# A change to a kernel

A Trainium2 kernel in Tile for eight cores. Each change is traced through the code before it is run; then its result is given, and at the end why.

## The inputs

From the reference program:

~~~python
D_MODEL = 2048
BATCH = 1
SEQ = 256
DEPTH = 1
D_MIX = D_MODEL
CONV_W = D_MIX // 2
CONV_GROUPS = 16
GLA_HEADS = 4
GLA_DV = D_MIX - CONV_W
HEAD_V = GLA_DV // GLA_HEADS
GLA_DK = GLA_DV // 2
HEAD_K = GLA_DK // GLA_HEADS
GATE_RANK = 16
GATE_TAU = 16
CHUNK = 64
CONV_K = 3
D_FF = 5632
EPS = 1e-6
D_IN = 3 * CONV_W + 2 * GLA_DK + 2 * GLA_DV + GATE_RANK
kernel_name = "hybrid_conv_gla_convffn_adaln"
_drawn_inputs = setup_float32
def setup_float32(seed: int = 0) -> dict:
    key = jax.random.key(0)
    ks = jax.random.split(key, 20)
    n = jax.random.normal
    f = jnp.float32
    L = DEPTH
    return {
        "x": n(ks[0], (BATCH, SEQ, D_MODEL), f),
        "c": n(ks[1], (BATCH, D_MODEL), f),
        "w_mod": n(ks[2], (L, D_MODEL, 6 * D_MODEL), f) * (0.5 * D_MODEL ** -0.5),
        "b_mod": 0.01 * n(ks[3], (L, 6 * D_MODEL), f),
        "mix_pre_w": 1.0 + 0.05 * n(ks[4], (L, D_MODEL), f),
        "mix_post_w": 1.0 + 0.05 * n(ks[5], (L, D_MODEL), f),
        "w_in": n(ks[6], (L, D_MODEL, D_IN), f) * D_MODEL ** -0.5,
        "conv_w": n(ks[7], (L, CONV_K, CONV_W), f) * CONV_K ** -0.5,
        "gate_w2": n(ks[8], (L, GATE_RANK, GLA_DK), f) * GATE_RANK ** -0.5,
        "gate_b": 0.01 * n(ks[9], (L, GLA_DK), f),
        "gla_norm_w": 1.0 + 0.05 * n(ks[10], (L, HEAD_V), f),
        "w_out": n(ks[11], (L, D_MIX, D_MODEL), f) * D_MIX ** -0.5,
        "ffn_pre_w": 1.0 + 0.05 * n(ks[12], (L, D_MODEL), f),
        "ffn_post_w": 1.0 + 0.05 * n(ks[13], (L, D_MODEL), f),
        "w_up": n(ks[14], (L, D_MODEL, 2 * D_FF), f) * D_MODEL ** -0.5,
        "ffn_conv_w": n(ks[15], (L, CONV_K, 2 * D_FF), f) * CONV_K ** -0.5,
        "w_down": n(ks[16], (L, D_FF, D_MODEL), f) * D_FF ** -0.5,
    }
def setup_float32(seed=0):
    import zlib
    import numpy as np
    out = dict(_drawn_inputs(seed))
    spreads = {}
    factors = {'b_mod': 3.431,
     'mix_post_w': 3.486,
     'gate_b': 8.0,
     'gla_norm_w': 7.809,
     'ffn_pre_w': 2.985,
     'ffn_post_w': 3.92}
    for name, (base, spread) in spreads.items():
        noise = np.random.default_rng([zlib.crc32(name.encode()), seed]).standard_normal(out[name].shape)
        drawn = base * np.exp(spread * noise) if base else spread * noise
        out[name] = __import__('jax').numpy.asarray(drawn.astype(out[name].dtype))
    for name, factor in factors.items():
        out[name] = (out[name] * factor).astype(out[name].dtype)
    return out
def setup_inputs():
    return {k: jnp.asarray(v).astype(jnp.bfloat16) for k, v in setup_float32(0).items()}
~~~

## The kernel

This version passes the check below.

~~~python
import numpy as np
import ml_dtypes
import concourse.bass as bass
import concourse.tile as tile
from concourse import mybir
BF = mybir.dt.bfloat16
F32 = mybir.dt.float32
ALU = mybir.AluOpType
ACTF = mybir.ActivationFunctionType
EPS = 1e-6
D = 2048
DFF = 5632
GROUPS = [list(range(8))]
QK_SCALE = 128.0 ** -0.5
def input_shard_spec():
    return {
        "w_out": (None, ("core_a", "core_b", "hbm"), None),
        "w_down": (None, ("core_a", "core_b", "hbm"), None),
    }
def _level_masks():
    j = np.arange(128)[:, None]
    i = np.arange(128)[None, :]
    m = np.zeros((128, 8, 128), np.float32)
    for l in range(7):
        b = 1 << l
        m[:, l + 1, :] = (i // (2 * b) == j // (2 * b)) & ((i // b) % 2 == 1) & ((j // b) % 2 == 0)
    m[:, 0, :] = i == j
    return (m * QK_SCALE).astype(ml_dtypes.bfloat16)
def kernel(tc, ins, outs):
    nc = tc.nc
    out = outs[0]
    V, S, P, G = nc.vector, nc.scalar, nc.tensor, nc.gpsimd
    ET = mybir.EngineType
    ident_d = nc.inline_tensor(np.eye(128, dtype=ml_dtypes.bfloat16), "ident")
    masks_d = nc.inline_tensor(_level_masks(), "lvmasks")
    sel = np.zeros((128, 240), np.float32)
    sel[np.arange(128), 112 + np.arange(128) % 16] = 1.0
    sel_d = nc.inline_tensor(sel.astype(ml_dtypes.bfloat16), "selsum")
    blk = (np.arange(128)[:, None] % 16 == np.arange(128)[None, :] % 16).astype(np.float32)
    blk_d = nc.inline_tensor(blk, "blkones")
    flag = np.zeros((8, 128, 1), np.int32)
    flag[4:] = 1
    flag_d = nc.inline_tensor(flag, "glaflag")
    from contextlib import ExitStack
    with ExitStack() as es:
        wp = es.enter_context(tc.tile_pool(name="wp", bufs=1))
        t8 = es.enter_context(tc.tile_pool(name="t8", bufs=3))
        cp = es.enter_context(tc.tile_pool(name="cp", bufs=1))
        mp = es.enter_context(tc.tile_pool(name="mp", bufs=2))
        rp = es.enter_context(tc.tile_pool(name="rp", bufs=1))
        ps = es.enter_context(tc.tile_pool(name="ps", bufs=4, space=bass.MemoryType.PSUM))
        mA_rx = rp.tile([128, 8, 4], F32, name="mA_rx")
        mB_rx = rp.tile([128, 8, 2], F32, name="mB_rx")
        mS_rx = rp.tile([128, 8, 4], F32, name="mS_rx")
        mC_rx = rp.tile([128, 8, 2], F32, name="mC_rx")
        y_rx = [rp.tile([128, 8, 256], BF, name=f"y_rx{i}") for i in range(2)]
        h_rx = rp.tile([128, 16, 256], BF, name="h_rx")
        f_rx = [t[:].rearrange("p a b -> p (a b)") for t in y_rx]
        hh_rx = [h_rx[:, 8 * i:8 * i + 8, :] for i in range(2)]
        shared = [mA_rx[:], mB_rx[:], mS_rx[:], mC_rx[:], h_rx[:]] + [t[:] for t in y_rx]
        cc = es.enter_context(tc.collective(replica_groups=GROUPS, shared_outs=shared, sems=16))
        sems = iter(cc.sems)
        es.enter_context(tc.manual_schedule(engines={ET.PE, ET.Activation, ET.SP, ET.DVE, ET.Pool}))
        def send(dst, src, **kw):
            sm = next(sems)
            inc = cc.remote_dma_broadcast_einops(dst, src, remote_sem=sm, **kw)
            cc.wait_inc(sm, inc, acquire=[dst])
        def allgather(dst, src):
            send(dst, src, repeat="R p f -> S p R f")
        chain = []
        DEPTH = 3
        SYNC = mybir.DependencyInfo(mybir.DependencyClass.Sync, mybir.DependencyReason.DATA)
        todo = []
        held = []
        def load(dst, src):
            todo.append((dst, src))
        def hold(inst):
            held.append(inst)
        def issue(n=1000):
            for dst, src in todo[:n]:
                i = nc.sync.dma_start(out=dst, in_=src)
                if len(chain) >= DEPTH:
                    tc.add_manual_dep(i.ins, chain[-DEPTH].ins.name, SYNC, reason="pace")
                while held:
                    tc.add_manual_dep(i.ins, held.pop().ins.name, SYNC, reason="send first")
                chain.append(i)
            del todo[:n]
        def small(dst, src):
            return nc.sync.dma_start(out=dst, in_=src)
        epsc = cp.tile([128, 1], F32, name="epsc")
        G.memset(epsc[:], EPS)
        def rsqrt(dst, src, scale=1.0):
            S.activation(dst, src, ACTF.Ln, bias=epsc[0:dst.shape[0], :], scale=scale)
            S.activation(dst, dst, ACTF.Exp, scale=-0.5)
        def bank(tag="b", bufs=None):
            return ps.tile([128, 512], F32, tag=tag, name=tag, **({"bufs": bufs} if bufs else {}))
        def joint():
            S.preload_act_table_set("natural_log_exp_and_others")
        def silu_set():
            S.preload_act_table(ACTF.Silu)
        ident = cp.tile([128, 128], BF, name="ident")
        identf = cp.tile([128, 128], F32, name="identf")
        masks = cp.tile([128, 8, 128], BF, name="masks")
        selt = cp.tile([128, 240], BF, name="selt")
        blkt = cp.tile([128, 128], F32, name="blkt")
        isgla = cp.tile([128, 1], mybir.dt.int32, name="isgla")
        crow = cp.tile([128, 16], BF, name="crow")
        cact = cp.tile([128, 16], BF, name="cact")
        browA = cp.tile([1, 512], BF, name="browA")
        browB = cp.tile([1, 4, 256], BF, name="browB")
        one1 = cp.tile([1, 1], BF, name="one1")
        onesD = cp.tile([128, 128], BF, name="onesD")
        onesH = cp.tile([128, 128], BF, name="onesH")
        vr1 = cp.tile([16, 128], BF, name="vr1")
        vrows = cp.tile([96, 128], BF, name="vrows")
        vecs = cp.tile([128, 96], F32, name="vecs")
        prew = cp.tile([128, 16], F32, name="prew")
        gw = cp.tile([32, 128], BF, name="gw")
        xown = cp.tile([32, 2048], BF, name="xown")
        alr = cp.tile([32, 256], BF, name="alr")
        act = cp.tile([128, 6, 256], BF, name="act")
        wA = wp.tile([128, 16, 512], BF, tag="mAC", name="wA")
        wB = wp.tile([128, 16, 768], BF, tag="mBwd", name="wB")
        win = wp.tile([128, 12544], BF, tag="winwg", name="win")
        wa = win[:, 0:256].rearrange("p (k f) -> p k f", f=16)
        wq = win[:, 256:2304].rearrange("p (k f) -> p k f", f=128)
        wk = win[:, 2304:4352].rearrange("p (k f) -> p k f", f=128)
        w1 = win[:, 4352:8448].rearrange("p (k f) -> p k f", f=256)
        w2 = win[:, 8448:12544].rearrange("p (k f) -> p k f", f=256)
        wout = wp.tile([128, 2, 2048], BF, name="wout")
        x_sb = t8.tile([128, 2, 2048], BF, tag="t8", name="x_sb")
        silu_set()
        xv = ins["x"][0].rearrange("(h p) d -> p h d", p=128)
        load(x_sb[:, 0, :], xv[:, 0, :])
        load(x_sb[:, 1, :], xv[:, 1, :])
        issue()
        S.dma_start(out=crow[:], in_=ins["c"][0].rearrange("(p k) -> p k", k=16))
        S.dma_start(out=ident[:], in_=ident_d[:, :])
        pid = nc.sync.partition_id()
        r4 = nc.sync.snap(pid % 4)
        isg = nc.sync.snap(pid // 4)
        offa = nc.sync.snap(r4 * (256 - 128 * isg) + isg * 3072)
        offb = nc.sync.snap(r4 * (256 - 128 * isg) + isg * (3584 - 128) + 128)
        off1 = nc.sync.snap(r4 * 256 + isg * 3072 + 1024)
        off2 = nc.sync.snap(r4 * 256 + isg * 3072 + 2048)
        mod = ins["w_mod"][0].rearrange("(p k) n -> p k n", k=16)
        bmod = ins["b_mod"]
        small(browA[:], bmod[:, bass.ds(pid * 512, 512)])
        for i in range(4):
            load(wA[:, 4 * i:4 * i + 4, :], mod[:, 4 * i:4 * i + 4, bass.ds(pid * 512, 512)])
        wi = ins["w_in"][0].rearrange("(k p) n -> p k n", p=128)
        load(wa, wi[:, :, 6144:6160])
        for w_, o_, n_ in ((wq, offa, 128), (wk, offb, 128), (w1, off1, 256), (w2, off2, 256)):
            for i in range(2):
                load(w_[:, 8 * i:8 * i + 8, :], wi[:, 8 * i:8 * i + 8, bass.ds(o_, n_)])
        for i in range(2):
            load(wout[:, i, :], ins["w_out"][0][i * 128:(i + 1) * 128, :])
        for slot, q in ((0, 0), (1, 2), (2, 1)):
            for i in range(2):
                load(wB[:, 8 * i:8 * i + 8, slot * 256:(slot + 1) * 256],
                     mod[:, 8 * i:8 * i + 8, bass.ds(pid * 256 + 4096 + 2048 * q, 256)])
        G.memset(one1[:], 1.0)
        G.memset(onesD[:], 1.0 / 2048)
        G.memset(onesH[:], 1.0 / 256)
        G.memset(alr[:], 1.0)
        G.memset(vrows[:], 0.0)
        G.memset(act[0:64, 5, :], 0.0)
        rows = lambda nm: ins[nm][0].rearrange("(t p) -> t p", p=128)
        fcw = ins["ffn_conv_w"][0]
        S.dma_start(out=vr1[:], in_=rows("mix_pre_w"))
        issue(5)
        small(gw[0:16, :], ins["gate_w2"][0][:, bass.ds(r4 * 128, 128)])
        small(gw[16:17, :], ins["gate_b"][:, bass.ds(r4 * 128, 128)])
        issue(1)
        def smalls():
            issue(3)
            small(masks[:], masks_d[:, :, :])
            small(vrows[48:50, :], rows("gla_norm_w"))
            small(vrows[50:56, :], ins["conv_w"][0][:, bass.ds(r4 * 256, 256)].rearrange("k (t p) -> k t p", p=128))
            issue(1)
            small(vrows[0:16, :], rows("mix_post_w"))
            small(vrows[16:32, :], rows("ffn_pre_w"))
            small(vrows[32:48, :], rows("ffn_post_w"))
            issue(1)
            for g in range(2):
                small(vrows[56 + 15 * g:71 + 15 * g, :],
                      fcw[:, bass.ds(pid * 704 + g * DFF, 640)].rearrange("k (t p) -> k t p", p=128))
                small(vrows[86:89, 64 * g:64 * g + 64], fcw[:, bass.ds(pid * 704 + g * DFF + 640, 64)])
            issue(1)
            small(isgla[:], flag_d[bass.ds(pid, 1), :, :].rearrange("o p f -> (o p) f"))
            small(browB[:, 0:3, :],
                  bmod[:, 4096:4096 + 6144].rearrange("o (q f) -> o q f", q=3)[:, :, bass.ds(pid * 256, 256)])
            issue(5)
            for h in range(2):
                small(xown[16 * h:16 * h + 16, :], ins["x"][0][bass.ds(pid * 16 + 128 * h, 16), :])
            issue(2)
        xn = t8.tile([128, 2, 2048], BF, tag="t8", name="xn")
        sq = t8.tile([128, 2, 2048], BF, tag="t8", name="sq")
        ssx = cp.tile([128, 2], F32, name="ssx")
        rsx = cp.tile([128, 2], F32, name="rsx")
        ssp = cp.tile([128, 2, 2], F32, name="ssp")
        XC = 1152
        for h in range(2):
            S.activation(sq[:, h, 0:XC], x_sb[:, h, 0:XC], ACTF.Square, accum_out=ssp[:, h, 0:1])
            V.scalar_tensor_tensor(sq[:, h, XC:], x_sb[:, h, XC:], 1.0, x_sb[:, h, XC:], ALU.mult, ALU.mult,
                                   accum_out=ssp[:, h, 1:2])
            V.tensor_tensor(ssx[:, h:h + 1], ssp[:, h, 0:1], ssp[:, h, 1:2], ALU.add)
            if h == 0:
                S.activation(cact[:], crow[:], ACTF.Silu)
                joint()
                rsqrt(rsx[:, 0:1], ssx[:, 0:1], 1.0 / D)
                V.tensor_scalar(xn[:, 0, :], x_sb[:, 0, :], rsx[:, 0:1], None, ALU.mult)
        rsqrt(rsx[:, 1:2], ssx[:, 1:2], 1.0 / D)
        V.tensor_scalar(xn[:, 1, :], x_sb[:, 1, :], rsx[:, 1:2], None, ALU.mult)
        xnT = t8.tile([128, 16, 256], BF, tag="t8", name="xnT")
        def mod_cols(w, c0, brow, ncol, krange, acc):
            for k in krange:
                if k == 0:
                    for j in range(ncol):
                        P.matmul(acc[:, j:j + 1], brow(j), one1[:], start=(j == 0), stop=False, skip_group_check=True)
                for j in range(ncol):
                    P.matmul(acc[:, j:j + 1], w[:, k, c0 + j * 128:c0 + (j + 1) * 128], cact[:, k:k + 1],
                             start=False, stop=(k == 15), skip_group_check=True)
        def mod_res(acc, ncol, nm):
            res = cp.tile([128, ncol], F32, name=nm)
            i = V.tensor_copy(res[:], acc[:, 0:ncol])
            return res, i
        accA = bank()
        bA = lambda j: browA[0:1, j * 128:(j + 1) * 128]
        for h in range(2):
            for q in range(4):
                b = ps.tile([128, 4, 128], BF, tag="tr", name="tr", bufs=2)
                for t in range(4):
                    dt_ = 4 * q + t
                    P.transpose(b[:, t, :], xn[:, h, dt_ * 128:(dt_ + 1) * 128], ident[:])
                dst = xnT[:, 4 * q:4 * q + 4, h * 128:(h + 1) * 128]
                if q % 2 == 0:
                    V.tensor_copy(dst, b[:])
                else:
                    S.copy(dst, b[:])
            if h == 0:
                mod_cols(wA, 0, bA, 4, range(0, 4), accA)
        bv1 = ps.tile([128, 16], BF, tag="tr", name="trv1", bufs=2)
        P.transpose(bv1[:, 0:16], vr1[:], ident[0:16, 0:16])
        V.tensor_copy(prew[:], bv1[:, 0:16])
        mod_cols(wA, 0, bA, 4, range(4, 16), accA)
        mA, mA_copy = mod_res(accA, 4, "mA")
        allgather(mA_rx[:], mA[:])
        hold(mA_copy)
        smalls()
        def late_vectors():
            bv = ps.tile([128, 96], BF, tag="tr", name="trv", bufs=2)
            P.transpose(bv[:, 0:96], vrows[:], ident[0:96, 0:96])
            V.tensor_copy(vecs[:], bv[:, 0:96])
        xT = cp.tile([128, 2, 2, 8, 16], F32, name="xT")
        def own_x():
            V.tensor_copy(identf[:], ident[:])
            bx = bank()
            for j in range(2):
                for c in range(8):
                    t, pos = 2 * c + j, 8 * j + c
                    P.matmul(bx[:, pos * 32:(pos + 1) * 32], xown[:, t * 128:(t + 1) * 128], ident[0:32, 0:32],
                             start=True, stop=True)
            S.copy(xT[:].rearrange("p h a b c -> p (a b) h c"), bx[:].rearrange("p (q h c) -> p q h c", h=2, c=16))
        def dummy(n, w=256):
            bd = ps.tile([128, 512], F32, tag="s", name="dummy", bufs=2)
            for _ in range(n):
                P.matmul(bd[:, 0:w], onesD[:], hdum[:, 0:w], start=True, stop=True)
        preA = cp.tile([128, 16], F32, name="preA")
        V.scalar_tensor_tensor(preA[:], mA_rx[:, 4:8, :].rearrange("p a b -> p (a b)"), 1.0, prew[:],
                               ALU.add, ALU.mult)
        shm = mA_rx[:, 0:4, :].rearrange("p a b -> p (a b)")
        hT = t8.tile([128, 16, 256], BF, tag="t8", name="hT")
        for t in range(16):
            if t % 3 == 2:
                S.activation(hT[:, t, :], xnT[:, t, :], ACTF.Identity, bias=shm[:, t:t + 1], scale=preA[:, t:t + 1])
            else:
                V.tensor_scalar(hT[:, t, :], xnT[:, t, :], preA[:, t:t + 1], shm[:, t:t + 1], ALU.mult, ALU.add)
        def proj(dst, w, c0, m):
            for k in range(16):
                P.matmul(dst, w[:, k, c0:c0 + m], hT[:, k, :], start=(k == 0), stop=(k == 15))
                yield
        def run(g, n=1000):
            for _ in range(n):
                if next(g, 0) == 0:
                    return
        def seq(*gs):
            for g in gs:
                for _ in g:
                    yield 1
        ba = bank()
        run(seq(proj(ba[0:16, 0:256], wa, 0, 16)))
        V.tensor_copy(alr[0:16, :], ba[0:16, 0:256])
        bq = bank()
        run(seq(proj(bq[:, 0:256], wq, 0, 128)))
        bg = bank()
        P.matmul(bg[:, 0:256], gw[0:17, :], alr[0:17, :], start=True, stop=True)
        run(seq(proj(bq[:, 256:512], wk, 0, 128)))
        z = t8.tile([128, 256], F32, tag="m2", name="z", bufs=6)
        zn = t8.tile([128, 256], F32, tag="m2", name="zn", bufs=6)
        ga = cp.tile([128, 256], F32, name="ga")
        S.copy(z[:], bg[:, 0:256])
        V.scalar_tensor_tensor(zn[:], z[:], -1.0, z[:], ALU.mult, ALU.min)
        S.activation(zn[:], zn[:], ACTF.Exp)
        S.activation(zn[:], zn[:], ACTF.Ln, bias=1.0)
        V.scalar_tensor_tensor(ga[:], z[:], 0.0, zn[:], ALU.min, ALU.subtract)
        S.activation(ga[:], ga[:], ACTF.Exp, scale=1.0 / 16)
        qk = cp.tile([128, 2, 256], BF, name="qk")
        S.copy(qk[:, 0, :], bq[:, 0:256])
        S.copy(qk[:, 1, :], bq[:, 256:512])
        silu_set()
        b1 = bank()
        b2 = bank()
        drip = seq(proj(b1[:, 0:256], w1, 0, 128), proj(b1[:, 256:512], w1, 128, 128))
        drip2 = seq(proj(b2[:, 0:256], w2, 0, 128), proj(b2[:, 256:512], w2, 128, 128))
        S_sb = cp.tile([128, 8, 2, 128], BF, name="S_sb")
        qp = cp.tile([128, 256], BF, name="qp")
        kq = cp.tile([128, 256], BF, name="kq")
        vc = cp.tile([128, 2, 256], BF, name="vc")
        vt = cp.tile([128, 2, 256], BF, name="vt")
        Ts = [ga]
        V.tensor_tensor(qp[:], qk[:, 0, :], ga[:], ALU.mult)
        G.tensor_copy(kq[:], qk[:, 1, :])
        lev = [ps.tile([128, 2, 2, 128], F32, tag="s", name=f"lev{i}", bufs=2) for i in range(4)]
        def smm(l, lhs, rhs):
            for h in range(2):
                P.matmul(lev[l // 2][:, l % 2, h, :], lhs[:, h * 128:(h + 1) * 128],
                         rhs[:, h * 128:(h + 1) * 128], start=True, stop=True)
        def step(n):
            run(drip, n)
        step(8)
        smm(0, qk[:, 1, :], qk[:, 0, :])
        for l in range(7):
            if l == 4:
                run(drip)
                S.copy(vc[:, 0, :], b1[:, 0:256])
                S.copy(vc[:, 1, :], b1[:, 256:512])
            if l < 4:
                run(drip, 6)
            else:
                run(drip2, 6)
            if l == 6:
                bt = ps.tile([128, 2, 256], BF, tag="tr", name="trvt", bufs=2)
                for h in range(2):
                    for t in range(2):
                        P.transpose(bt[:, h, t * 128:(t + 1) * 128], vc[:, t, h * 128:(h + 1) * 128], ident[:])
                S.copy(vt[:], bt[:])
            smm(l + 1, kq, qp)
            B = 1 << l
            nb = 256 // (2 * B)
            qv = qp[:].rearrange("p (n t b) -> p n t b", t=2, b=B)
            kv = kq[:].rearrange("p (n t b) -> p n t b", t=2, b=B)
            tv = Ts[l][:].rearrange("p (n t) -> p n t", t=2)
            V.tensor_tensor(qv[:, :, 1, :], qv[:, :, 1, :], tv[:, :, 0].unsqueeze(2).to_broadcast([128, nb, B]), ALU.mult)
            G.tensor_tensor(kv[:, :, 0, :], kv[:, :, 0, :], tv[:, :, 1].unsqueeze(2).to_broadcast([128, nb, B]), ALU.mult)
            if l < 6:
                T2 = cp.tile([128, nb], F32, name=f"T{l}")
                V.tensor_tensor(T2[:], tv[:, :, 0], tv[:, :, 1], ALU.mult)
                Ts.append(T2)
            if l % 2 == 0:
                i = l // 2
                V.tensor_tensor(S_sb[:, 2 * i:2 * i + 2, :, :], lev[i][:],
                                masks[:, 2 * i:2 * i + 2, :].unsqueeze(2).to_broadcast([128, 2, 2, 128]), ALU.mult)
        run(drip2)
        late_vectors()
        sr = cp.tile([128, 2, 256], BF, name="sr")
        S.activation(sr[:].rearrange("p a b -> p (a b)"), b2[:], ACTF.Silu)
        joint()
        u = t8.tile([128, 2, 256], F32, tag="m2", name="u", bufs=6)
        cv = t8.tile([128, 2, 256], F32, tag="m2", name="cv", bufs=6)
        V.tensor_tensor(u[:].rearrange("p a b -> p (a b)"), vc[:].rearrange("p a b -> p (a b)"), b2[:], ALU.mult)
        for t in range(2):
            S.activation(cv[:, t, :], u[:, t, :], ACTF.Copy, scale=vecs[:, 54 + t:55 + t])
        b128 = bank()
        P.matmul(b128[:, 0:128], kq[:, 0:128], qp[:, 128:256], start=True, stop=True)
        S128 = cp.tile([128, 128], BF, name="S128")
        V.tensor_scalar(S128[:], b128[:, 0:128], QK_SCALE, None, ALU.mult)
        bo = bank()
        osq = cp.tile([128, 512], BF, name="osq")
        bss = bank()
        for h in range(2):
            for d in range(2):
                o_ = bo[:, h * 256 + d * 128: h * 256 + (d + 1) * 128]
                for l in range(8):
                    P.matmul(o_, vt[:, h, d * 128:(d + 1) * 128], S_sb[:, l, h, :], start=(l == 0),
                             stop=(l == 7 and h == 0))
                if h == 1:
                    P.matmul(o_, vt[:, 0, d * 128:(d + 1) * 128], S128[:], start=False, stop=True)
            S.activation(osq[:, h * 256:(h + 1) * 256], bo[:, h * 256:(h + 1) * 256], ACTF.Square)
        for h in range(2):
            for d in range(2):
                P.matmul(bss[:, h * 128:(h + 1) * 128], onesH[:], osq[:, h * 256 + d * 128:h * 256 + (d + 1) * 128],
                         start=(d == 0), stop=(d == 1))
        rso = cp.tile([128, 256], F32, name="rso")
        og = cp.tile([128, 2, 256], BF, name="og")
        yg = cp.tile([128, 2, 256], BF, name="yg")
        y = cp.tile([128, 2, 256], BF, name="y")
        ysend = [t8.tile([128, 8, 16, 16], BF, tag="ys", name=f"ys{i}", bufs=2) for i in range(2)]
        def half(h):
            return slice(h * 128, h * 128 + 128)
        def conv_mix(h):
            lo, hs = h * 128, half(h)
            for t in range(2):
                for sft, kk in ((1, 1), (2, 0)):
                    a = max(lo, sft)
                    V.scalar_tensor_tensor(cv[:, t, a:lo + 128], u[:, t, a - sft:lo + 128 - sft],
                                           vecs[:, 50 + 2 * kk + t:51 + 2 * kk + t], cv[:, t, a:lo + 128],
                                           ALU.mult, ALU.add)
            V.tensor_tensor(y[:, :, hs], qk[:, :, hs], cv[:, :, hs], ALU.mult)
            for d in range(2):
                V.scalar_tensor_tensor(og[:, d, hs], bo[:, h * 256 + d * 128:h * 256 + (d + 1) * 128],
                                       vecs[:, 48 + d:49 + d], sr[:, d, hs], ALU.mult, ALU.mult)
        def gla_mix(h):
            hs = half(h)
            V.tensor_tensor(yg[:, :, hs], og[:, :, hs], rso[:, hs].unsqueeze(1).to_broadcast([128, 2, 128]), ALU.mult)
            V.copy_predicated(y[:, :, hs], isgla[:].unsqueeze(2).to_broadcast([128, 2, 128]), yg[:, :, hs])
        def w_out(h):
            for q in range(4):
                b = bank("s", 2) if q % 2 else bank()
                for a in range(4):
                    pos = 4 * q + a
                    dt_ = 2 * (pos % 8) + pos // 8
                    for f in range(2):
                        P.matmul(b[:, a * 128:(a + 1) * 128], wout[:, f, dt_ * 128:(dt_ + 1) * 128], y[:, f, half(h)],
                                 start=(f == 0), stop=(f == 1))
                dst = ysend[h][:, :, 4 * q:4 * q + 4, :].rearrange("p r a t -> p a r t")
                src = b[:].rearrange("p (a r t) -> p a r t", a=4, t=16)
                if q % 2 == 1 or h == 0:
                    i = S.copy(dst, src)
                else:
                    V.tensor_copy(dst, src)
            if h == 0:
                hold(i)
            send(y_rx[h][:], ysend[h][:].rearrange("p r a b -> p r (a b)"), rearrange="R p S f -> S p R f")
        conv_mix(0)
        for h in range(2):
            rsqrt(rso[:, half(h)], bss[:, half(h)])
        gla_mix(0)
        conv_mix(1)
        gla_mix(1)
        w_out(0)
        issue(2)
        accB = bank()
        mod_cols(wB, 0, lambda j: browB[0:1, 0, j * 128:(j + 1) * 128], 2, range(16), accB)
        mB, _ = mod_res(accB, 2, "mB")
        allgather(mB_rx[:], mB[:])
        w_out(1)
        accS = bank("s", 2)
        mod_cols(wB, 256, lambda j: browB[0:1, 2 - j // 2, (j % 2) * 128:(j % 2 + 1) * 128], 4, range(16), accS)
        mS, _ = mod_res(accS, 4, "mS")
        allgather(mS_rx[:], mS[:])
        own_x()
        wdn = wp.tile([128, 6, 2048], BF, tag="mBwd", name="wdn")
        wug = wp.tile([128, 16, 704], BF, tag="winwg", name="wug")
        wuv = wp.tile([128, 16, 704], BF, name="wuv")
        wC = wp.tile([128, 16, 256], BF, tag="mAC", name="wC")
        wu = ins["w_up"][0].rearrange("(k p) n -> p k n", p=128)
        for c0, c1 in ((0, 256), (256, 512), (512, 704)):
            for k in range(0, 16, 8):
                load(wuv[:, k:k + 8, c0:c1], wu[:, k:k + 8, bass.ds(pid * 704 + DFF + c0, c1 - c0)])
                load(wug[:, k:k + 8, c0:c1], wu[:, k:k + 8, bass.ds(pid * 704 + c0, c1 - c0)])
        for i in range(2):
            load(wC[:, 8 * i:8 * i + 8, :], mod[:, 8 * i:8 * i + 8, bass.ds(pid * 256 + 10240, 256)])
        wd = ins["w_down"][0]
        V.memset(wdn[0:64, 5, :], 0.0)
        for f in range(5):
            load(wdn[:, f, :], wd[f * 128:(f + 1) * 128, :])
        load(wdn[64:128, 5, :], wd[640:704, :])
        issue()
        small(selt[:], sel_d[:, :])
        small(blkt[:], blk_d[:, :])
        small(browB[:, 3, :], bmod[:, bass.ds(pid * 256 + 10240, 256)])
        v3 = lambda ap: ap.rearrange("p (a b) -> p a b", b=16)
        bc_d = lambda t_: t_[:].rearrange("p a b -> p (a b)").unsqueeze(2).to_broadcast([128, 16, 16])
        bc_t = lambda ap: ap.unsqueeze(1).to_broadcast([128, 16, 16])
        jc = lambda ap: ap.rearrange("p c j -> p j c")
        vjc = lambda c0: vecs[:, c0:c0 + 16].rearrange("p (c j) -> p j c", j=2)
        gm = cp.tile([128, 2, 8], F32, name="gm")
        f2A = cp.tile([128, 2, 8], F32, name="f2A")
        shf = cp.tile([128, 2, 8], F32, name="shf")
        x1 = [cp.tile([128, 16, 16], F32, name=f"x1{h}") for h in range(2)]
        x1t = [cp.tile([128, 256], F32, name=f"x1t{h}") for h in range(2)]
        def stats(src, tag):
            s2 = cp.tile([128, 16, 16], BF, name=f"s2{tag}")
            S.activation(s2[:], src, ACTF.Square)
            bs = bank()
            for t in range(16):
                P.matmul(bs[:, 0:16], onesD[:], s2[:, t, :], start=(t == 0), stop=(t == 15))
            rs = cp.tile([128, 16], F32, name=f"rs{tag}")
            rsqrt(rs[:], bs[:, 0:16])
            return rs
        bsum = [None, None]
        ry = [None, None]
        for h in range(2):
            bsum[h] = bank()
            for s in range(8):
                P.matmul(bsum[h][:, 0:256], ident[:], y_rx[h][:, s, :], start=(s == 0), stop=(s == 7))
            ry[h] = stats(v3(bsum[h][:, 0:256]), f"y{h}")
            if h == 0:
                V.tensor_tensor(gm[:], jc(mB_rx[:]), vjc(0), ALU.mult)
                V.scalar_tensor_tensor(f2A[:], jc(mS_rx[:, :, 0:2]), 1.0, vjc(16), ALU.add, ALU.mult)
                V.tensor_copy(shf[:], jc(mS_rx[:, :, 2:4]))
            X = x1[h][:]
            V.tensor_tensor(X, v3(bsum[h][:, 0:256]), bc_d(gm), ALU.mult)
            V.tensor_tensor(X, X, bc_t(ry[h][:]), ALU.mult)
            V.tensor_tensor(X, X, xT[:, h, :, :, :].rearrange("p a b c -> p (a b) c"), ALU.add)
            r2 = stats(X, f"x{h}")
            h2 = t8.tile([128, 16, 16], F32, tag="m2", name="h2", bufs=6)
            h2b = cp.tile([128, 16, 16], BF, name=f"h2b{h}")
            V.tensor_tensor(h2[:], X, bc_d(f2A), ALU.mult)
            V.tensor_tensor(h2[:], h2[:], bc_t(r2[:]), ALU.mult)
            V.tensor_tensor(h2b[:], h2[:], bc_d(shf), ALU.add)
            allgather(hh_rx[h], h2b[:].rearrange("p a b -> p (a b)"))
        silu_set()
        bt1 = bank()
        for h in range(2):
            for j in range(2):
                P.matmul(bt1[:, h * 256 + j * 128:h * 256 + (j + 1) * 128],
                         x1[h][:, j * 8:(j + 1) * 8, :].rearrange("p c t -> p (c t)"), identf[:], start=True, stop=True)
            S.copy(x1t[h][:], bt1[:, h * 256:(h + 1) * 256])
        kpos = lambda k: (k % 2) * 8 + k // 2
        def hk(k, h=None):
            p_ = kpos(k)
            r_ = slice(0, 16) if h is None else slice(8 * h, 8 * h + 8)
            return h_rx[:, r_, p_ * 16:(p_ + 1) * 16]
        def conv_tile(b, vcol, step_, nm):
            wv = [vecs[:, vcol + step_ * i:vcol + step_ * i + 1] for i in range(3)]
            a_ = mp.tile([128, 256], F32, name=nm)
            S.activation(a_[:], b, ACTF.Copy, scale=wv[2])
            V.scalar_tensor_tensor(a_[:, 1:], b[:, 0:255], wv[1], a_[:, 1:], ALU.mult, ALU.add)
            V.scalar_tensor_tensor(a_[:, 2:], b[:, 0:254], wv[0], a_[:, 2:], ALU.mult, ALU.add)
            return a_
        def gate(t, b):
            ag = conv_tile(b[:, 0:256], 56 + t, 5, "ag")
            av = conv_tile(b[:, 256:512], 71 + t, 5, "av")
            sg = mp.tile([128, 256], F32, name="sg")
            S.activation(sg[:], ag[:], ACTF.Silu)
            V.tensor_tensor(act[:, t, :], sg[:], av[:], ALU.mult)
        bp = [bank(), bank()]
        for h in range(2):
            for k in range(16):
                for t in range(2):
                    for half, w in ((0, wug), (1, wuv)):
                        o_ = half * 256 + h * 128
                        P.matmul(bp[t][:, o_:o_ + 128], w[:, k, t * 128:(t + 1) * 128], hk(k, h),
                                 start=(k == 0 and half == 0 and h == 0), stop=(k == 15), skip_group_check=True)
        gate(0, bp[0])
        gate(1, bp[1])
        b = bank()
        for k in range(16):
            P.matmul(b[0:64, 0:256], wug[:, k, 640:704], hk(k), start=(k == 0), stop=(k == 15), skip_group_check=True)
            P.matmul(b[64:128, 0:256], wuv[:, k, 640:704], hk(k), start=(k == 0), stop=(k == 15), skip_group_check=True)
        at = conv_tile(b[:, 0:256], 86, 1, "ag")
        sg = mp.tile([128, 256], F32, name="sg")
        S.activation(sg[64:128, :], at[0:64, :], ACTF.Silu)
        V.tensor_tensor(act[64:128, 5, :], sg[64:128, :], at[64:128, :], ALU.mult)
        for t in range(2, 5):
            b = bank()
            for half, w in ((0, wug), (1, wuv)):
                for k in range(16):
                    P.matmul(b[:, half * 256:(half + 1) * 256], w[:, k, t * 128:(t + 1) * 128], hk(k),
                             start=(k == 0), stop=(k == 15))
            gate(t, b)
        joint()
        accC = bank()
        mod_cols(wC, 0, lambda j: browB[0:1, 3, j * 128:(j + 1) * 128], 2, range(16), accC)
        mC, _ = mod_res(accC, 2, "mC")
        allgather(mC_rx[:], mC[:])
        fsend = [t8.tile([128, 2048], BF, tag="ys", name=f"fs{c}", bufs=2) for c in range(2)]
        gfB = cp.tile([128, 256], F32, name="gfB")
        def down(h, c):
            b = bank()
            for f in range(6):
                P.matmul(b[:], act[:, f, h * 128:(h + 1) * 128], wdn[:, f, c * 512:(c + 1) * 512],
                         start=(f == 0), stop=(f == 5))
            if c % 2 == 0:
                V.tensor_copy(fsend[h][:, c * 512:(c + 1) * 512], b[:])
            else:
                S.copy(fsend[h][:, c * 512:(c + 1) * 512], b[:])
        def fx(h, c0, c1):
            send(f_rx[h][:, c0 * 512:c1 * 512], fsend[h][:, c0 * 512:c1 * 512], rearrange="R (S t) f -> S (R t) f")
        def gfprep():
            gfp = cp.tile([128, 2, 8], F32, name="gfp")
            V.tensor_tensor(gfp[:], jc(mC_rx[:]), vjc(32), ALU.mult)
            gfl = t8.tile([128, 2, 8, 16], F32, tag="m2", name="gfl", bufs=6)
            V.tensor_copy(gfl[:], gfp[:].unsqueeze(3).to_broadcast([128, 2, 8, 16]))
            bgf = bank()
            for j in range(2):
                P.matmul(bgf[:, j * 128:(j + 1) * 128], gfl[:, j, :, :].rearrange("p c t -> p (c t)"), identf[:],
                         start=True, stop=True)
            S.copy(gfB[:], bgf[:, 0:256])
        def zsum(h, b, cs):
            for c in cs:
                P.matmul(b[:, 0:256], selt[:, 112 - c * 16:240 - c * 16], f_rx[h][:, c * 256:(c + 1) * 256],
                         start=(c == 0), stop=(c == 7))
        def final(h, bz):
            fsq = cp.tile([128, 256], BF, name=f"fsq{h}")
            ssf = cp.tile([128, 1], F32, name=f"ssf{h}")
            S.activation(fsq[:], bz[:, 0:256], ACTF.Square, accum_out=ssf[:])
            zg = t8.tile([128, 256], F32, tag="m2", name="zg", bufs=6)
            V.tensor_tensor(zg[:], bz[:, 0:256], gfB[:], ALU.mult)
            bst = bank()
            P.matmul(bst[:, 0:1], blkt[:], ssf[:], start=True, stop=True)
            rsf = cp.tile([128, 1], F32, name=f"rsf{h}")
            rsqrt(rsf[:], bst[:, 0:1], 1.0 / D)
            fin = cp.tile([128, 256], BF, name=f"fin{h}")
            V.scalar_tensor_tensor(fin[:], zg[:], rsf[:], x1t[h][:], ALU.mult, ALU.add)
            o_rx = hh_rx[h]
            send(o_rx, fin[:].rearrange_multi_partition("(c t) f -> c t f", c=8), repeat="R c t f -> S (R t) c f")
            nc.sync.dma_start(out=out[0, h * 128:(h + 1) * 128, :].rearrange("t (c f) -> t c f", c=8), in_=o_rx)
        for c in range(4):
            down(0, c)
            if c % 2 == 1:
                fx(0, c - 1, c + 1)
            if c == 1:
                gfprep()
        for c in range(2):
            down(1, c)
            fx(1, c, c + 1)
        bz0 = bank("s", 2)
        zsum(0, bz0, range(8))
        down(1, 2)
        fx(1, 2, 3)
        final(0, bz0)
        down(1, 3)
        fx(1, 3, 4)
        bz1 = bank("s", 2)
        zsum(1, bz1, range(8))
        final(1, bz1)
~~~

## The check

Each version is built for the chip and then run in the instruction-level simulator with its race detector on. The run must end, and the outputs must be finite and agree with the reference within bounds. A version can fail by a data race, a semaphore race, a deadlock, NaN or inf, wrong values, a read of memory that it has not written, or a refusal by the build. The simulator fills memory that was never written with NaN and refuses most reads of bytes that still belong to an earlier tile. Tile gives a tile its slot at its first write; tiles of one tag take their slots in the order in which the code first writes them, while other ready work may be reordered; a deadlock over slots is found when the kernel is built. The race detector takes semaphore waits and drains, with what follows from them, as order. Queue order serves between TensorE's matmuls and transposes, except in the row-tile case below; on another engine it does not order a compute instruction's write after an earlier compute instruction's read, whatever the distance. It also counts as data races, when nothing orders them, two engines on one PSUM bank and 32-partition quadrant, reads included; two matmuls from different row tiles of one tiling mode into one bank and quadrant; and two Pool instructions in which different Q7 cores both read or both write the same 16 partitions, the cores being counted from each operand's start partition. A wait on an engine's compute instruction covers its earlier compute instructions. Most reads of SBUF or PSUM bytes last written under another tensor's name are refused, padding included.

## Change 1, to the kernel above

~~~diff
--- before.py
+++ after.py
@@ -58,7 +58,7 @@
         f_rx = [t[:].rearrange("p a b -> p (a b)") for t in y_rx]
         hh_rx = [h_rx[:, 8 * i:8 * i + 8, :] for i in range(2)]
         shared = [mA_rx[:], mB_rx[:], mS_rx[:], mC_rx[:], h_rx[:]] + [t[:] for t in y_rx]
-        cc = es.enter_context(tc.collective(replica_groups=GROUPS, shared_outs=shared, sems=16))
+        cc = es.enter_context(tc.collective(replica_groups=GROUPS, shared_outs=shared, sems=17))
         sems = iter(cc.sems)
         es.enter_context(tc.manual_schedule(engines={ET.PE, ET.Activation, ET.SP, ET.DVE, ET.Pool}))
         def send(dst, src, **kw):
@@ -129,7 +129,7 @@
         w2 = win[:, 8448:12544].rearrange("p (k f) -> p k f", f=256)
         wout = wp.tile([128, 2, 2048], BF, name="wout")
         x_sb = t8.tile([128, 2, 2048], BF, tag="t8", name="x_sb")
-        silu_set()
+        joint()
         xv = ins["x"][0].rearrange("(h p) d -> p h d", p=128)
         load(x_sb[:, 0, :], xv[:, 0, :])
         load(x_sb[:, 1, :], xv[:, 1, :])
@@ -190,10 +190,9 @@
             small(isgla[:], flag_d[bass.ds(pid, 1), :, :].rearrange("o p f -> (o p) f"))
             small(browB[:, 0:3, :],
                   bmod[:, 4096:4096 + 6144].rearrange("o (q f) -> o q f", q=3)[:, :, bass.ds(pid * 256, 256)])
-            issue(5)
+            issue(9)
             for h in range(2):
                 small(xown[16 * h:16 * h + 16, :], ins["x"][0][bass.ds(pid * 16 + 128 * h, 16), :])
-            issue(2)
         xn = t8.tile([128, 2, 2048], BF, tag="t8", name="xn")
         sq = t8.tile([128, 2, 2048], BF, tag="t8", name="sq")
         ssx = cp.tile([128, 2], F32, name="ssx")
@@ -205,13 +204,11 @@
             V.scalar_tensor_tensor(sq[:, h, XC:], x_sb[:, h, XC:], 1.0, x_sb[:, h, XC:], ALU.mult, ALU.mult,
                                    accum_out=ssp[:, h, 1:2])
             V.tensor_tensor(ssx[:, h:h + 1], ssp[:, h, 0:1], ssp[:, h, 1:2], ALU.add)
-            if h == 0:
-                S.activation(cact[:], crow[:], ACTF.Silu)
-                joint()
-                rsqrt(rsx[:, 0:1], ssx[:, 0:1], 1.0 / D)
-                V.tensor_scalar(xn[:, 0, :], x_sb[:, 0, :], rsx[:, 0:1], None, ALU.mult)
-        rsqrt(rsx[:, 1:2], ssx[:, 1:2], 1.0 / D)
-        V.tensor_scalar(xn[:, 1, :], x_sb[:, 1, :], rsx[:, 1:2], None, ALU.mult)
+            rsqrt(rsx[:, h:h + 1], ssx[:, h:h + 1], 1.0 / D)
+        for h in range(2):
+            V.tensor_scalar(xn[:, h, :], x_sb[:, h, :], rsx[:, h:h + 1], None, ALU.mult)
+        silu_set()
+        S.activation(cact[:], crow[:], ACTF.Silu)
         xnT = t8.tile([128, 16, 256], BF, tag="t8", name="xnT")
         def mod_cols(w, c0, brow, ncol, krange, acc):
             for k in krange:
@@ -229,7 +226,7 @@
         bA = lambda j: browA[0:1, j * 128:(j + 1) * 128]
         for h in range(2):
             for q in range(4):
-                b = ps.tile([128, 4, 128], BF, tag="tr", name="tr", bufs=2)
+                b = ps.tile([128, 4, 128], BF, tag=("tr", "s")[q // 2], name="tr", bufs=2)
                 for t in range(4):
                     dt_ = 4 * q + t
                     P.transpose(b[:, t, :], xn[:, h, dt_ * 128:(dt_ + 1) * 128], ident[:])
@@ -238,12 +235,11 @@
                     V.tensor_copy(dst, b[:])
                 else:
                     S.copy(dst, b[:])
-            if h == 0:
-                mod_cols(wA, 0, bA, 4, range(0, 4), accA)
+        joint()
         bv1 = ps.tile([128, 16], BF, tag="tr", name="trv1", bufs=2)
         P.transpose(bv1[:, 0:16], vr1[:], ident[0:16, 0:16])
         V.tensor_copy(prew[:], bv1[:, 0:16])
-        mod_cols(wA, 0, bA, 4, range(4, 16), accA)
+        mod_cols(wA, 0, bA, 4, range(0, 16), accA)
         mA, mA_copy = mod_res(accA, 4, "mA")
         allgather(mA_rx[:], mA[:])
         hold(mA_copy)
@@ -368,25 +364,27 @@
         joint()
         u = t8.tile([128, 2, 256], F32, tag="m2", name="u", bufs=6)
         cv = t8.tile([128, 2, 256], F32, tag="m2", name="cv", bufs=6)
-        V.tensor_tensor(u[:].rearrange("p a b -> p (a b)"), vc[:].rearrange("p a b -> p (a b)"), b2[:], ALU.mult)
-        for t in range(2):
-            S.activation(cv[:, t, :], u[:, t, :], ACTF.Copy, scale=vecs[:, 54 + t:55 + t])
+        for h in range(2):
+            hs = slice(h * 128, h * 128 + 128)
+            V.tensor_tensor(u[:, :, hs], vc[:, :, hs], b2[:].rearrange("p (t s) -> p t s", t=2)[:, :, hs], ALU.mult)
+            for t in range(2):
+                G.tensor_scalar(cv[:, t, hs], u[:, t, hs], vecs[:, 54 + t:55 + t], None, ALU.mult)
         b128 = bank()
         P.matmul(b128[:, 0:128], kq[:, 0:128], qp[:, 128:256], start=True, stop=True)
         S128 = cp.tile([128, 128], BF, name="S128")
         V.tensor_scalar(S128[:], b128[:, 0:128], QK_SCALE, None, ALU.mult)
-        bo = bank()
+        bos = [bank(), bank("s", 2)]
         osq = cp.tile([128, 512], BF, name="osq")
         bss = bank()
         for h in range(2):
             for d in range(2):
-                o_ = bo[:, h * 256 + d * 128: h * 256 + (d + 1) * 128]
+                o_ = bos[h][:, d * 128:(d + 1) * 128]
                 for l in range(8):
                     P.matmul(o_, vt[:, h, d * 128:(d + 1) * 128], S_sb[:, l, h, :], start=(l == 0),
                              stop=(l == 7 and h == 0))
                 if h == 1:
                     P.matmul(o_, vt[:, 0, d * 128:(d + 1) * 128], S128[:], start=False, stop=True)
-            S.activation(osq[:, h * 256:(h + 1) * 256], bo[:, h * 256:(h + 1) * 256], ACTF.Square)
+            S.activation(osq[:, h * 256:(h + 1) * 256], bos[h][:, 0:256], ACTF.Square)
         for h in range(2):
             for d in range(2):
                 P.matmul(bss[:, h * 128:(h + 1) * 128], onesH[:], osq[:, h * 256 + d * 128:h * 256 + (d + 1) * 128],
@@ -408,7 +406,7 @@
                                            ALU.mult, ALU.add)
             V.tensor_tensor(y[:, :, hs], qk[:, :, hs], cv[:, :, hs], ALU.mult)
             for d in range(2):
-                V.scalar_tensor_tensor(og[:, d, hs], bo[:, h * 256 + d * 128:h * 256 + (d + 1) * 128],
+                V.scalar_tensor_tensor(og[:, d, hs], bos[h][:, d * 128:(d + 1) * 128],
                                        vecs[:, 48 + d:49 + d], sr[:, d, hs], ALU.mult, ALU.mult)
         def gla_mix(h):
             hs = half(h)
@@ -416,7 +414,7 @@
             V.copy_predicated(y[:, :, hs], isgla[:].unsqueeze(2).to_broadcast([128, 2, 128]), yg[:, :, hs])
         def w_out(h):
             for q in range(4):
-                b = bank("s", 2) if q % 2 else bank()
+                b = ps.tile([128, 512], F32, tag="tr", name="wob", bufs=2) if q % 2 else bank()
                 for a in range(4):
                     pos = 4 * q + a
                     dt_ = 2 * (pos % 8) + pos // 8
@@ -439,7 +437,6 @@
         conv_mix(1)
         gla_mix(1)
         w_out(0)
-        issue(2)
         accB = bank()
         mod_cols(wB, 0, lambda j: browB[0:1, 0, j * 128:(j + 1) * 128], 2, range(16), accB)
         mB, _ = mod_res(accB, 2, "mB")
@@ -455,10 +452,10 @@
         wuv = wp.tile([128, 16, 704], BF, name="wuv")
         wC = wp.tile([128, 16, 256], BF, tag="mAC", name="wC")
         wu = ins["w_up"][0].rearrange("(k p) n -> p k n", p=128)
-        for c0, c1 in ((0, 256), (256, 512), (512, 704)):
-            for k in range(0, 16, 8):
-                load(wuv[:, k:k + 8, c0:c1], wu[:, k:k + 8, bass.ds(pid * 704 + DFF + c0, c1 - c0)])
-                load(wug[:, k:k + 8, c0:c1], wu[:, k:k + 8, bass.ds(pid * 704 + c0, c1 - c0)])
+        for c0, c1, st in ((0, 256, 8), (256, 704, 4)):
+            for k in range(0, 16, st):
+                load(wuv[:, k:k + st, c0:c1], wu[:, k:k + st, bass.ds(pid * 704 + DFF + c0, c1 - c0)])
+                load(wug[:, k:k + st, c0:c1], wu[:, k:k + st, bass.ds(pid * 704 + c0, c1 - c0)])
         for i in range(2):
             load(wC[:, 8 * i:8 * i + 8, :], mod[:, 8 * i:8 * i + 8, bass.ds(pid * 256 + 10240, 256)])
         wd = ins["w_down"][0]
@@ -498,13 +495,14 @@
             ry[h] = stats(v3(bsum[h][:, 0:256]), f"y{h}")
             if h == 0:
                 V.tensor_tensor(gm[:], jc(mB_rx[:]), vjc(0), ALU.mult)
-                V.scalar_tensor_tensor(f2A[:], jc(mS_rx[:, :, 0:2]), 1.0, vjc(16), ALU.add, ALU.mult)
-                V.tensor_copy(shf[:], jc(mS_rx[:, :, 2:4]))
             X = x1[h][:]
             V.tensor_tensor(X, v3(bsum[h][:, 0:256]), bc_d(gm), ALU.mult)
             V.tensor_tensor(X, X, bc_t(ry[h][:]), ALU.mult)
             V.tensor_tensor(X, X, xT[:, h, :, :, :].rearrange("p a b c -> p (a b) c"), ALU.add)
             r2 = stats(X, f"x{h}")
+            if h == 0:
+                V.scalar_tensor_tensor(f2A[:], jc(mS_rx[:, :, 0:2]), 1.0, vjc(16), ALU.add, ALU.mult)
+                V.tensor_copy(shf[:], jc(mS_rx[:, :, 2:4]))
             h2 = t8.tile([128, 16, 16], F32, tag="m2", name="h2", bufs=6)
             h2b = cp.tile([128, 16, 16], BF, name=f"h2b{h}")
             V.tensor_tensor(h2[:], X, bc_d(f2A), ALU.mult)
@@ -512,12 +510,6 @@
             V.tensor_tensor(h2b[:], h2[:], bc_d(shf), ALU.add)
             allgather(hh_rx[h], h2b[:].rearrange("p a b -> p (a b)"))
         silu_set()
-        bt1 = bank()
-        for h in range(2):
-            for j in range(2):
-                P.matmul(bt1[:, h * 256 + j * 128:h * 256 + (j + 1) * 128],
-                         x1[h][:, j * 8:(j + 1) * 8, :].rearrange("p c t -> p (c t)"), identf[:], start=True, stop=True)
-            S.copy(x1t[h][:], bt1[:, h * 256:(h + 1) * 256])
         kpos = lambda k: (k % 2) * 8 + k // 2
         def hk(k, h=None):
             p_ = kpos(k)
@@ -530,9 +522,9 @@
             V.scalar_tensor_tensor(a_[:, 1:], b[:, 0:255], wv[1], a_[:, 1:], ALU.mult, ALU.add)
             V.scalar_tensor_tensor(a_[:, 2:], b[:, 0:254], wv[0], a_[:, 2:], ALU.mult, ALU.add)
             return a_
-        def gate(t, b):
-            ag = conv_tile(b[:, 0:256], 56 + t, 5, "ag")
-            av = conv_tile(b[:, 256:512], 71 + t, 5, "av")
+        def gate(t, bg_, bv_):
+            ag = conv_tile(bg_, 56 + t, 5, "ag")
+            av = conv_tile(bv_, 71 + t, 5, "av")
             sg = mp.tile([128, 256], F32, name="sg")
             S.activation(sg[:], ag[:], ACTF.Silu)
             V.tensor_tensor(act[:, t, :], sg[:], av[:], ALU.mult)
@@ -544,8 +536,14 @@
                         o_ = half * 256 + h * 128
                         P.matmul(bp[t][:, o_:o_ + 128], w[:, k, t * 128:(t + 1) * 128], hk(k, h),
                                  start=(k == 0 and half == 0 and h == 0), stop=(k == 15), skip_group_check=True)
-        gate(0, bp[0])
-        gate(1, bp[1])
+        bt1 = bank()
+        for h in range(2):
+            for j in range(2):
+                P.matmul(bt1[:, h * 256 + j * 128:h * 256 + (j + 1) * 128],
+                         x1[h][:, j * 8:(j + 1) * 8, :].rearrange("p c t -> p (c t)"), identf[:], start=True, stop=True)
+            S.copy(x1t[h][:], bt1[:, h * 256:(h + 1) * 256])
+        for t in range(2):
+            gate(t, bp[t][:, 0:256], bp[t][:, 256:512])
         b = bank()
         for k in range(16):
             P.matmul(b[0:64, 0:256], wug[:, k, 640:704], hk(k), start=(k == 0), stop=(k == 15), skip_group_check=True)
@@ -555,28 +553,35 @@
         S.activation(sg[64:128, :], at[0:64, :], ACTF.Silu)
         V.tensor_tensor(act[64:128, 5, :], sg[64:128, :], at[64:128, :], ALU.mult)
         for t in range(2, 5):
-            b = bank()
+            b = [bank(), bank("s", 2)]
             for half, w in ((0, wug), (1, wuv)):
                 for k in range(16):
-                    P.matmul(b[:, half * 256:(half + 1) * 256], w[:, k, t * 128:(t + 1) * 128], hk(k),
-                             start=(k == 0), stop=(k == 15))
-            gate(t, b)
+                    P.matmul(b[half][:, 0:256], w[:, k, t * 128:(t + 1) * 128], hk(k), start=(k == 0), stop=(k == 15))
+            gate(t, b[0][:, 0:256], b[1][:, 0:256])
+            if t == 3:
+                accC = ps.tile([128, 512], F32, tag="tr", name="accC", bufs=2)
+                mod_cols(wC, 0, lambda j: browB[0:1, 3, j * 128:(j + 1) * 128], 2, range(16), accC)
+                mC, _ = mod_res(accC, 2, "mC")
+                allgather(mC_rx[:], mC[:])
         joint()
-        accC = bank()
-        mod_cols(wC, 0, lambda j: browB[0:1, 3, j * 128:(j + 1) * 128], 2, range(16), accC)
-        mC, _ = mod_res(accC, 2, "mC")
-        allgather(mC_rx[:], mC[:])
         fsend = [t8.tile([128, 2048], BF, tag="ys", name=f"fs{c}", bufs=2) for c in range(2)]
         gfB = cp.tile([128, 256], F32, name="gfB")
+        dbank = {}
+        def down_mm(h, c, fs, first, last):
+            if first:
+                dbank[h, c] = bank()
+            b = dbank[h, c]
+            for n, f in enumerate(fs):
+                P.matmul(b[:], act[:, f, h * 128:(h + 1) * 128], wdn[:, f, c * 512:(c + 1) * 512],
+                         start=(first and n == 0), stop=(last and n == len(fs) - 1))
+        def down_out(h, c):
+            b = dbank[h, c]
+            m = c * 512 + 256
+            V.tensor_copy(fsend[h][:, c * 512:m], b[:, 0:256])
+            S.copy(fsend[h][:, m:(c + 1) * 512], b[:, 256:512])
         def down(h, c):
-            b = bank()
-            for f in range(6):
-                P.matmul(b[:], act[:, f, h * 128:(h + 1) * 128], wdn[:, f, c * 512:(c + 1) * 512],
-                         start=(f == 0), stop=(f == 5))
-            if c % 2 == 0:
-                V.tensor_copy(fsend[h][:, c * 512:(c + 1) * 512], b[:])
-            else:
-                S.copy(fsend[h][:, c * 512:(c + 1) * 512], b[:])
+            down_mm(h, c, range(6), True, True)
+            down_out(h, c)
         def fx(h, c0, c1):
             send(f_rx[h][:, c0 * 512:c1 * 512], fsend[h][:, c0 * 512:c1 * 512], rearrange="R (S t) f -> S (R t) f")
         def gfprep():
@@ -593,12 +598,14 @@
             for c in cs:
                 P.matmul(b[:, 0:256], selt[:, 112 - c * 16:240 - c * 16], f_rx[h][:, c * 256:(c + 1) * 256],
                          start=(c == 0), stop=(c == 7))
-        def final(h, bz):
+        def final_a(h, bz):
             fsq = cp.tile([128, 256], BF, name=f"fsq{h}")
             ssf = cp.tile([128, 1], F32, name=f"ssf{h}")
             S.activation(fsq[:], bz[:, 0:256], ACTF.Square, accum_out=ssf[:])
             zg = t8.tile([128, 256], F32, tag="m2", name="zg", bufs=6)
             V.tensor_tensor(zg[:], bz[:, 0:256], gfB[:], ALU.mult)
+            return ssf, zg
+        def final_b(h, ssf, zg, parts):
             bst = bank()
             P.matmul(bst[:, 0:1], blkt[:], ssf[:], start=True, stop=True)
             rsf = cp.tile([128, 1], F32, name=f"rsf{h}")
@@ -606,24 +613,39 @@
             fin = cp.tile([128, 256], BF, name=f"fin{h}")
             V.scalar_tensor_tensor(fin[:], zg[:], rsf[:], x1t[h][:], ALU.mult, ALU.add)
             o_rx = hh_rx[h]
-            send(o_rx, fin[:].rearrange_multi_partition("(c t) f -> c t f", c=8), repeat="R c t f -> S (R t) c f")
-            nc.sync.dma_start(out=out[0, h * 128:(h + 1) * 128, :].rearrange("t (c f) -> t c f", c=8), in_=o_rx)
-        for c in range(4):
+            n = 8 // parts
+            for i in range(parts):
+                cs = slice(i * n, i * n + n)
+                send(o_rx[:, cs, :], fin[i * n * 16:(i + 1) * n * 16, :].rearrange_multi_partition("(c t) f -> c t f", c=n),
+                     repeat="R c t f -> S (R t) c f")
+            for i in range(parts):
+                cs = slice(i * n, i * n + n)
+                (nc.sync, nc.scalar)[i].dma_start(
+                    out=out[0, h * 128:(h + 1) * 128, i * n * 256:(i + 1) * n * 256].rearrange("t (c f) -> t c f", c=n),
+                    in_=o_rx[:, cs, :])
+        for c in range(2):
+            down_mm(0, c, (0, 1, 2, 3, 5), True, False)
+        for c in range(2):
+            down_mm(0, c, (4,), False, True)
+            down_out(0, c)
+        fx(0, 0, 2)
+        gfprep()
+        for c in range(2, 4):
             down(0, c)
-            if c % 2 == 1:
-                fx(0, c - 1, c + 1)
-            if c == 1:
-                gfprep()
-        for c in range(2):
-            down(1, c)
-            fx(1, c, c + 1)
+        fx(0, 2, 4)
+        down(1, 0)
+        fx(1, 0, 1)
+        down(1, 1)
+        fx(1, 1, 2)
         bz0 = bank("s", 2)
         zsum(0, bz0, range(8))
+        sa = final_a(0, bz0)
         down(1, 2)
         fx(1, 2, 3)
-        final(0, bz0)
+        final_b(0, *sa, 1)
         down(1, 3)
         fx(1, 3, 4)
         bz1 = bank("s", 2)
         zsum(1, bz1, range(8))
-        final(1, bz1)
+        sb = final_a(1, bz1)
+        final_b(1, *sb, 2)
~~~

### Trace

1. Hunks, in order.
 - `sems=17`.
 - `joint()` replaces the first `silu_set()`.
 - `issue(9)` replaces 5+2, and the `issue(2)` after `w_out(0)` goes.
 - The norm loop is reordered; `cact` moves after `silu_set()`.
 - Transposes q=2,3 move to PSUM tag `s`; `mod_cols` for `accA` runs whole.
 - `u` is split by halves; `cv` is made by `G.tensor_scalar`.
 - `bo` becomes `bos[0]` (tag `b`) and `bos[1]` (tag `s`).
 - Odd banks of `w_out` move to `tr`.
 - w_up loads are cut differently.
 - `f2A`/`shf` and `bt1` come later.
 - `gate` takes two APs; tiles 2..4 use two banks; `accC` moves to `tr` after t=3.
 - `down` splits into `down_mm`/`down_out`, with f=4 last for two banks.
 - `final` splits, and the last send is in two parts with an ACT-issued store.

2. Do 17 semaphores suffice? Sends: mA, y0, mB, y1, mS (5); h2b twice (7); mC (8); `fx(0,0,2)`, `fx(0,2,4)` (10); `fx(1,·)` four times (14); `final_b(0)` one (15); `final_b(1)` two (17). Each takes its own `next(sems)`, so no two increments share one. Exact.

3. Are all loads issued? After x, `todo` holds 4 wA + 1 wa + 8 + 2 wout + 6 wB = 21. Issued: 5+1, then 3+1+1+1 = 12 in all, then 9 = 21. None is left, and `accB` finds wB written. The S copy held by `w_out(0)` is now popped by the later `issue()`, ahead of the wuv loads. That copy depends on nothing loaded there, so no cycle arises.

4. Norm loop. S: Square h0, Ln/Exp h0, Square h1, Ln/Exp h1, Silu. V: square h0, add h0, square h1, add h1, xn0, xn1. S waits for add h0, and V never waits for S before add h0 except on `ssp[:, 0, 0:1]`, written by the first Square. No cycle. `cact` is written before `mod_cols` reads it. Square now runs in the joint set; `stats` in the starting code already does so in that set. Ln and Exp are both in it, as the Trainium skill's ScalarE page states. Tag `t8`: x_sb, sq, xn take three slots; `xnT` needs one of them released before the first `V.tensor_copy(dst, b[:])`, and sq's last accesses are the h1 squares on S and V, ahead of it.

5. Banks: `b` 4 + `s` 2 + `tr` 2 = 8, unchanged. Tag `s` in first-write order: four transposes, lev0..3, `bos[1]`, `accS`, three of `b[1]`, bz0, bz1. `bos[1]` needs lev2 released: the `S_sb` multiply at l=4 reads it, before. `accS` needs lev3's slot, read at l=6. The first `b[1]` needs `bos[1]`, last read by `og` in `conv_mix(1)`. Every release precedes its need in all engines' orders. Tag `tr`: after `trv`, the four `wob` tiles, then `accC`; each `wob` is drained by an S copy before the second next one. Nothing sticks.

6. `bos` accumulation. For h=1: d=0 runs l=0..7 plus the S128 matmul, closed; then d=1 starts with its own flag in the same bank. The start clears bits, not data, and d=0 adds nothing later. Columns 0:128 and 128:256 are disjoint. Sums are kept.

7. Is the Pool operation legal? `G.tensor_scalar(cv[:, t, hs], u[:, t, hs], vecs[:, 54 + t:55 + t], ...)` has only SBUF operands, all from partition 0, with an fp32 [128,1] scalar. `vecs` is written by V in `late_vectors()`, `u` by V just above. Q7 cores keep their own 16 partitions in each of the four instructions, and the slices are disjoint. `conv_mix(0)` writes `cv` only to column 127 and reads u 0..126; `conv_mix(1)` reads u from 126, written in both halves. The Pool-to-V dependency is tracked by tile. Closed.

8. w_up: columns 0:256 in two k blocks of 8, 256:704 in four of 4, for both tensors. All 704 × 16 are covered, including 640:704.

9. `f2A`, `shf` stay ahead of h2's first use in h=0. `x1t` is written after the `bp` matmuls, still before `final_b`. Live `b` banks there: bp0, bp1, bt1, next b: four, and bp0 and bp1 drain in `gate`. S copies bt1 before the gates; PE has bt1 done behind matmuls that only need h_rx. No circle.

10. Gates: bp passes two APs of 256 columns; t=2..4 pass `b[0]`, `b[1]`. `conv_tile` slices 0:255 and 0:254 fit. accC: one start at j=0 clears the bank, later columns overwrite on clear bits; `stop` at k=15. wC is loaded and browB row 3 is written by the small DMA.

11. `down_mm`: banks (0,0) and (0,1) take f=0,1,2,3,5 with start on f=0, then f=4 with stop. Six terms each, in two different banks, so open groups do not clear one another. `act[:, 4, :]` is written before in V's order.

12. `down_out`: V reads `b[:, 0:256]` and S reads `b[:, 256:512]`, one bank, all quadrants. Is this a collision? On the chip it would be: the Trainium skill's PSUM page counts read against read. But both are accesses to one tile, and tile serializes any same-bank pair of two engines within a tensor, reads included; `final` likewise has S and V read `bz`. The two copies get a semaphore. Together they fill 512 columns before `fx` sends.

13. Last exchange. `final_b(1)` with parts=2: n=4, i=0 takes fin rows 0:64 to `o_rx[:, 0:4, :]`, i=1 rows 64:128 to 4:8. Rearranged 4×16×256; R·t = 128 rows. Stores: columns 0:1024 by SP, 1024:2048 by ACT, each reading its acquired slice. With parts=1, n=8 equals the old form. Could a peer still read h_rx when part 0 lands? The sender passed `zsum`, which needs every core's `fx` data, produced after that core's up-projection matmuls in PE order. y_rx overwrite by `fx` follows the h2b gather, which depends on every core's bsum reads. Ordered.

14. `final_a(0)` reads `gfB`, made in `gfprep` earlier. `*sa` unpacks ssf, zg; zg in `m2` (6 slots) has room.

15. Weighing: the riskiest access is the V/S pair on one bank in `down_out`, closed by tile's same-bank ordering within one tile. No fault followed from any step; the forecast is a pass, with leftover risk in the half-partition send.

Verdict before the run: it passes the check (chance of passing: 84 in 100).

### Result

The version passed the check.

## Why change 1 passed

A near version read memory that it had not written, or went out of bounds:

~~~text
concourse.bass_interp.WorkerFailure: Worker process crashed during simulation: 1 (exit code 1), 2 (exit code 1), 3 (exit code 1), 4 (exit code 1), 5 (exit code 1), 6 (exit code 1), 7 (exit code 1), 8 (exit code 1)
Worker 1 raised RuntimeError: Attempt to read data for sbuf tensor wB_148 (id: 36) accessed memory that's uninitialized
(The other workers' errors are in this exception's `raised`, and on stderr.)
~~~

From that version to this one:

~~~diff
--- before.py
+++ after.py
@@ -191,5 +191,5 @@
             small(browB[:, 0:3, :],
                   bmod[:, 4096:4096 + 6144].rearrange("o (q f) -> o q f", q=3)[:, :, bass.ds(pid * 256, 256)])
-            issue(8)
+            issue(9)
             for h in range(2):
                 small(xown[16 * h:16 * h + 16, :], ins["x"][0][bass.ds(pid * 16 + 128 * h, 16), :])
~~~

The count of staged weight loads is the fragile place. After the x loads, `todo` holds 4 for `wA`, 1 for `wa`, 8 for `wq`, `wk`, `w1` and `w2`, 2 for `wout` and 6 for `wB`: 21. `issue(5)` and `issue(1)` send 6, and the first four calls in `smalls()` send 3+1+1+1, making 12. The starting kernel sent 5 and 2 more there, and the last 2 by `issue(2)` after `w_out(0)`. The change removes that late call and the `issue(2)` that ended `smalls()`, so the one call left there must send all 9 that remain. `issue(9)` does.

With `issue(8)`, only 20 are sent. The one left is the second half of slot 2, `wB[:, 8:16, 512:768]`. `mod_cols(wB, 256, ...)` for `accS` reads columns 256 to 767 for every k, so it reads that block. The next `issue()` comes after `accS` in the code. The message names `wB_148` and uninitialized memory. It does not name the instruction; the `accS` matmuls are the likely reader, because `accB` reads only columns 0 to 255, which were loaded.

The deciding rule comes from the code and the message: `issue(n)` sends only the first n entries, and the simulator refuses most reads of unwritten bytes, this one of `wB` included.

The trace in hindsight. The forecast was right. Step 3 decided it: it counted 21 loads, 12 sent before the changed call and 9 by it, with none left, and the near version's run confirms that count, since one fewer leaves part of `wB` unwritten. That step named `accB` as the reader served; the block at risk is read by `accS`. Step 9 is loose where it says that the `bp` matmuls only need `h_rx`: they also read `wug` and `wuv`. Those loads do not depend on `bt1` or on the gates, so its conclusion stands. The pass settles, for the simulator, the doubts over the shared bank in `down_out`, the slots of tags `s` and `tr`, and the half-partition sends in `final_b`. The step 12 pair on the chip: not run.

To carry over. When a change merges or removes calls that each send a fixed number of queued loads, count the queue against all the remaining calls up to the first reader of the last queued block.
